# A change to a kernel

A Trainium2 kernel in raw Bass. Each change is traced through the code before it is run; then its result is given, and at the end why.

## The inputs

From the reference program:

~~~python
D_MODEL = 1024
BATCH = 1
SEQ = 256
DEPTH = 2
DEC_BATCH = 1
DEC_SEQ = 512
PAST_LEN = 128
N_MEM = 256
HY_WIDTH = 512
HY_CONV = 3
HY_EMB = 33
HY_BANDS = (HY_EMB - 1) // 2
HY_ORDER = 64
HY_DECAY_TARGET = 1e-2
HY_FAST_PCT = 0.3
HY_SLOW_PCT = 1.5
SSM_WIDTH = 512
SSM_HEAD_DIM = 64
SSM_HEADS = SSM_WIDTH // SSM_HEAD_DIM
SSM_GROUPS = 2
SSM_STATE = 128
SSM_CONV = 5
SSM_CHUNK = 128
BC_WIDTH = SSM_GROUPS * SSM_STATE
XBC_WIDTH = SSM_WIDTH + 2 * BC_WIDTH
MIX_WIDTH = HY_WIDTH + SSM_WIDTH
IN_WIDTH = 3 * HY_WIDTH + SSM_WIDTH + XBC_WIDTH + 2 * SSM_HEADS
XA_HEADS = 4
XA_HEAD_DIM = D_MODEL // XA_HEADS
D_FF = 4 * D_MODEL
EPS = 1e-5
kernel_name = "hyena_ssd_parallel_encoder"
f32 = jnp.float32
~~~

The reference program's inputs, by name, type and shape:

~~~text
x_prompt: float32 [1, 256, 1024]
x_sample: float32 [1, 512, 1024]
mem_prompt: float32 [1, 256, 1024]
mem_sample: float32 [1, 256, 1024]
norm_mix: float32 [2, 1024]
w_in: float32 [2, 1024, 3088]
hy_conv_w: float32 [2, 3, 1536]
hy_conv_b: float32 [2, 1536]
hy_fw1: float32 [2, 33, 64]
hy_fb1: float32 [2, 64]
hy_fw2: float32 [2, 64, 64]
hy_fb2: float32 [2, 64]
hy_fw3: float32 [2, 64, 1024]
hy_fb3: float32 [2, 1024]
hy_sin_freq: float32 [2, 64]
hy_bias: float32 [2, 512]
hy_norm: float32 [2, 512]
ssm_conv_w: float32 [2, 5, 1024]
ssm_conv_b: float32 [2, 1024]
ssm_dt_bias: float32 [2, 2, 8]
ssm_A_log: float32 [2, 2, 8]
ssm_D: float32 [2, 8]
ssm_norm: float32 [2, 512]
w_out: float32 [2, 1024, 1024]
norm_xattn: float32 [2, 1024]
norm_mem: float32 [2, 1024]
w_q: float32 [2, 1024, 1024]
w_kv: float32 [2, 1024, 2048]
w_o: float32 [2, 1024, 1024]
norm_mlp: float32 [2, 1024]
w_up: float32 [2, 1024, 4096]
w_down: float32 [2, 4096, 1024]
norm_final: float32 [1024]
~~~

## The kernel

This version passes the check below. Parts that the changes do not touch are left out, as marked.

~~~python
from contextlib import ExitStack
import numpy as np
import concourse.bass as bass
from concourse import mybir
F32 = mybir.dt.float32
F32R = mybir.dt.float32r
ALU = mybir.AluOpType
ACT = mybir.ActivationFunctionType
AX = mybir.AxisListType
P = 128
DEPTH = 2
D = 1024
KT = D // P
LP, LS = 256, 512
T = LP + LS
TT = T // P
# ... lines 17 to 24 left out
QUARTERS = 4
EPS = 1e-5
# ... lines 27 to 31 left out
C_IN, C_GATE, C_OUT, C_V0, C_K, C_V1, C_O, C_MLP = 0, 20, 24, 32, 36, 44, 48, 56
QUERY = 8
FAST = QUARTERS
CH = C_MLP + 16 * QUARTERS - 8 * FAST
STREAM = CH + QUERY + 8 * FAST
Q_LOADS = C_O // 2
IN_RAW = (QUERY // 2, QUERY // 4)
MLP_LOADS = tuple(C_MLP // 2 + n for n in IN_RAW)
LOADS = tuple(CH // 2 + 2 * FAST + n for n in IN_RAW)
AHEAD = 2
# ... lines 42 to 47 stand in the diff
PAR = {}
for _name, _n in (("g_next", 8), ("g_xa", 8), ("g_mem", 8), ("g_mlp", 8), ("hcw", 36), ("hcb", 12),
                  ("scw", 40), ("scb", 8), ("hbias", 4), ("hnorm", 4), ("snorm", 4), ("fb1", 1),
                  ("fb2", 1), ("freq", 1), ("dtb", 16), ("alog", 16), ("D", 8), ("fw1", 64), ("fw2", 64),
                  ("wdt", 128), ("g_mix", 8)):
    PAR[_name] = _off
    _off += _n
NPAR = _off
CONST = {n: i * P for i, n in enumerate(("ident", "upper", "lower", "maskf", "maskb", "ones"))}
# ... lines 57 to 74 left out
        self.eng, self.sem, self.base, self.n = eng, sem, 0, 0
    def link(self, ins):
        ins.then_inc(self.sem, 1)
        self.n += 1
        self.eng.wait_ge(self.sem, self.base + self.n)
SCRATCH = 4096
def build_trunk(nc, xT, memT, wstream, dft, fw3, params, consts, yT):
    ctx = ExitStack()
    with ctx:
        def sem(name):
            return ctx.enter_context(nc.semaphore(name))
        oF = SCRATCH + 128
        BASE = oF + 12288
        TB = 4 * KT * T
        oX, oA, oB = BASE, BASE + TB, BASE + 3 * TB
# ... lines 90 to 93 left out
        def place(name, shape, off, dt=F32):
            return nc.alloc_sbuf_tensor_at(name, shape, dt, offset=off)
# ... lines 96 to 102 left out
        X = place("X", [P, KT, T], oX)
        A_hi, A_lo = place("A_hi", [P, KT, T], oA, F32R), place("A_lo", [P, KT, T], oA + TB, F32R)
        B_hi, B_lo = place("B_hi", [P, KT, T], oB, F32R), place("B_lo", [P, KT, T], oB + TB, F32R)
        raw = place("raw", [P, AHEAD, D], oRAW)
        whi, wlo = place("whi", [P, 2, D], oHI, F32R), place("wlo", [P, 2, D], oLO, F32R)
# ... lines 108 to 110 left out
        rbc = small("rbc", [P, T])
        acc = small("acc", [P, T + 6])
        sq = small("sq", [P, T + 6])
        rmem_bc = small("rmem_bc", [P, M2])
        stat = small("stat", [P, 4, 8])
        rcol, rmem = small("rcol", [P, 8]), small("rmem", [P, 4])
# ... lines 117 to 120 left out
        oE = (at[0] + 255) // 256 * 256
# ... lines 122 to 158 left out
        dtf = place("dtf", [P, T], oB)
        cbs = sq[:, 0:256].rearrange("p (a b) -> p a b", a=2)
        dtw = place("dtw", [P, 4, 96], oB + 3072)
        dte = dtw[:, 1, :]
        m_hi, m_lo = place("m_hi", [P, KT, M2], oE, F32R), place("m_lo", [P, KT, M2], oE + 16384, F32R)
        mraw = place("mraw", [P, 2, M2], oE + 32768)
        kf = place("kf", [P, KT, M2], oA)
        vt = place("vt", [P, 4, D], oA + 16384)
        qfa = place("qfa", [P, 6, T], oE + 12288)
        qfb = place("qfb", [P, T], oA + 45056)
        prob = [place(f"prob{i}", [P, TT, NMEM], oA + 32768 + 6144 * i) for i in range(2)]
        probT = [place(f"probT{i}", [P, 2, T], oE + 32768 + 6144 * i) for i in range(2)]
        q_last = place("q_last", [P, T], oF)
# ... lines 172 to 178 stand in the diff
        q_prompt = place("q_prompt", [P, 4, LP // 2], oE + 4096)
        itab = place("itab", [P, 3, D], oB + 24576)
        yf = place("yf", [P, 4, T], oB + 36864)
        def combo(i):
            o = oA + 12288 * i if i < 4 else oE + 12288 * (i - 4)
            return tuple(place(f"mlp_{n}{i}", [P, 4, HALF_T], o + 6144 * j, F32R) for j, n in enumerate(("hi", "lo")))
        def query_combo(i, o):
            return tuple(place(f"q_{n}{i}", [P, 4, HALF_T], o + 6144 * j, F32R) for j, n in enumerate(("hi", "lo")))
        Q11, Q21, Q22, QT1, QT2, QT3, QT4 = q_combos = [query_combo(i, o) for i, o in enumerate(
            (oA + 32768, oB, oB + 12288, oE + 32768, oB + 24576, oB + 36864, oE))]
        q_quads = [[place(f"q_quad{i}", [P, HALF_T], o + 6144 + 4608) for i, o in enumerate(
            (oA + 32768, oE + 32768, oB, oB + 12288))], [place(f"q_quad{4 + i}", [P, HALF_T], oE + 16384 * (i // 2) + 1536 * (i % 2)) for i in range(4)]]
        spare = place("spare", [P, 512], oE + 30720)
# ... lines 192 to 232 left out
        G = [ctx.enter_context(nc.psum_tensor(f"G{i}", [P, 1024], F32)) for i in range(2)]
        M = [ctx.enter_context(nc.psum_tensor(f"M{i}", [P, 1024], F32)) for i in range(2)]
        PS, OUT_BANKS = (G[0], G[1], M[0]), (0, 1, 2, 1, 0, 1, 0, 1)
        MB = [M[0][:, 0:512], M[0][:, 512:1024], M[1][:, 0:512], M[1][:, 512:1024]]
        GB = [G[0][:, 0:512], G[0][:, 512:1024], G[1][:, 0:512], G[1][:, 512:1024]]
        def c_(name, a=0, b=P):
            o = CONST[name]
            return cst[:, o + a:o + b]
        def par_(name, i=0, n=1, rows=P):
            o = PAR[name] + i
            return par[0:rows, o:o + n]
        ident = c_("ident")
# ... lines 245 to 247 left out
        raw_in = [sem(f"raw_in{i}") for i in range(AHEAD)]
        ring_in = [sem(f"ring_in{i}") for i in range(2)]
        mem_in = [sem(f"mem_in{i}") for i in range(2)]
        fw3_in, out_done = sem("fw3_in"), sem("out_done")
        hi_done, neg_done, chunk_used = sem("hi_done"), sem("neg_done"), sem("chunk_used")
        half_used = sem("half_used")
        lo_in = [[sem(f"lo_in{s}_{h}") for h in range(2)] for s in range(2)]
        lo_first = sem("first_low_parts")
        psum_free = sem("psum_free")
        v_step = sem("vector_step")
        g_hi = sem("xg_hi")
        sq_done, acc_step = sem("square_done"), sem("acc_step")
        xg_mix = sem("xg_mix")
        st_sum, st_var, st_std, st_rc, st_bc, st_rbc = (sem(n) for n in (
# ... lines 262 to 283 left out
            "ssd_products", "cb_copied", "ssd_exp", "ssd_weights", "ssd_diag"))
        ssd_yf, xw_r, st_mm, h_up, off_mm, off_f, off_add = (sem(n) for n in (
            "ssd_diag_taken", "xw_ready", "state_product", "state_updated", "off_product", "off_taken", "off_added"))
        yg_r, yg_s, ys_v, ys_q, ys_r, ys_n, ys_t, ys_c, ys_hi = (sem(n) for n in (
            "gated_ready", "gated_square", "ssm_var", "ssm_std", "ssm_rcol", "ssm_scaled", "ssm_turned", "ssm_copied", "ssm_hi"))
        m_hid, m_lod = sem("mem_hi_done"), sem("mem_lo_done")
        v_ev = sem("v_evacuated")
# ... lines 291 to 296 stand in the diff
        u_neg = [sem(f"fast_neg{i}") for i in range(3)]
        u_lo = [sem(f"fast_low_in{i}") for i in range(3)]
        u_s = sem("weight_sums")
        u_p1, u_p5, u_v, u_u1, u_c = sem("p1_copied"), sem("p5_copied"), sem("p5_p7_added"), sem("p1_p6_added"), sem("fast_sum")
        u_c11, u_sq, u_h, u_hh, u_hl = (sem(n) for n in ("c11_relu", "c11_square", "fast_hidden", "fast_hidden_hi", "fast_hidden_lo"))
        q_lo, q_ev = sem("query_weight_lo"), sem("query_evacuated")
        NORMS, ROOTS, COLS = 5, 4, 3
        def sc_bank(h, t):
            return (MB if h else GB)[t // 2][:, (t % 2) * 256:(t % 2) * 256 + 256]
        def gate_bank(t):
            return GB[t] if t < 4 else MB[t - 2]
        def tr_bank(i):
            return (GB[0], GB[1], MB[3])[i]
# ... lines 310 to 315 left out
        Z_BANKS = ((GB[2], GB[3]), (GB[0], GB[1]))
        Z_PAIRS = [G[i][:, :].rearrange("p (a b) -> p a b", a=2) for i in (1, 0)]
        INV_SAMPLE = MB
        INV_PROMPT = [GB[2 + j // 2][:, (j % 2) * 256:(j % 2) * 256 + 256] for j in range(4)]
        Y_BANKS = (MB[2], MB[3])
        B_BANKS = (MB[0], MB[1], MB[0])
        def ring_value(L, n):
# ... lines 323 to 328 stand in the diff
            g0 = CONST["g_first"]
            sp.dma_start(raw[:, 0, :], wstream[0]).then_inc(raw_in[0], 16)
            sp.dma_start(cst[:, g0:g0 + KT], consts[:, g0:g0 + KT]).then_inc(s_gain, 16)
            for k in range(KT):
                sp.dma_start(X[:, k, :], xT[k * P:(k + 1) * P, :]).then_inc(x_in[k], 16)
            sp.dma_start(raw[:, 1, :], wstream[1]).then_inc(raw_in[1], 16)
            sp.dma_start(cst[:, 0:g0], consts[:, 0:g0]).then_inc(s_cst, 16)
# ... lines 336 to 338 left out
            def chunks(L, first, number, skipped=0):
                with sp.Fori(0, number // AHEAD) as i:
                    for s in range(AHEAD):
                        c = i * AHEAD + (first + s)
                        sp.wait_ge(hi_done, c * 2 + (L * CH * 2 + 2))
                        sp.dma_start(raw[:, s, :], wstream[c + (L * STREAM + skipped + AHEAD)]).then_inc(raw_in[s], 16)
            for L in range(DEPTH):
                sp.dma_start(ring[0:33, 0, 0:T], dft[N_FEAT][0:33, 0:T]).then_inc(ring_in[0], 16)
                chunks(L, 0, C_GATE + 2)
                sp.wait_ge(psum_free, L * TILES + 20 + 2)
                sp.dma_start(fw3_fwd, fw3[L][0:66, 0:HY]).then_inc(fw3_in, 16)
                sp.dma_start(fw3_bwd, fw3[L][0:66, HY:D]).then_inc(fw3_in, 16)
                sp.dma_start(acc[64:66, 0:T], dft[N_FEAT][64:66, 0:T]).then_inc(fw3_in, 16)
                for k in range(2):
                    c, w = L * CH + C_GATE + 2 + k, L * STREAM + C_GATE + 2 + k
                    if k == 1:
                        sp.wait_ge(chunk_used, L * CH + (C_GATE + 2))
                        for n in range(3):
                            sp.dma_start(win[:, n, :], dft[N_WIN + n]).then_inc(win_in, 16)
                    sp.wait_ge(hi_done, c * 2 + 2)
                    sp.dma_start(raw[:, k, :], wstream[w + AHEAD]).then_inc(raw_in[k], 16)
# ... lines 360 to 369 left out
                for k in range(KT):
                    c = L * CH + C_OUT + k
                    sp.wait_ge(hi_done, c * 2 + 2)
                    sp.dma_start(raw[:, k % AHEAD, :], wstream[L * STREAM + C_OUT + k + AHEAD]).then_inc(raw_in[k % AHEAD], 16)
# ... lines 374 to 384 left out
                def query_raw(p, row, freed):
                    sp.wait_ge(q_lo, freed)
                    sp.dma_start(raw[:, row, :], wstream[first + 2 * p + row]).then_inc(raw_in[row], 16)
                sp.wait_ge(psum_free, L * TILES + T_O + 2)
                sp.wait_ge(chunk_used, L * CH + C_O)
# ... lines 390 to 399 left out
                for q in range(QUARTERS):
# ... lines 401 to 413 left out
                    pair(2, raw, raw_in)
                    pair(3, raw_b, raw_b_in)
                    pair(4, raw, raw_in)
                    for m in range(6 if L == DEPTH - 1 and q == QUARTERS - 1 else 8):
                        c = L * CH + C_MLP + 8 * q + m
                        sp.wait_ge(hi_done, c * 2 + 2)
                        sp.dma_start(raw[:, m % 2, :], wstream[w + 8 + m + AHEAD]).then_inc(raw_in[m % 2], 16)
# ... lines 421 to 430 stand in the diff
                for h in range(2):
# ... lines 432 to 437 stand in the diff
                for c in range(0 if L else AHEAD, C_MLP):
                    low_halves(L, c)
                for q in range(QUARTERS):
                    U, w = (L * FAST + q) * 4, L * STREAM + QUERY + C_MLP + 16 * q
                    def pair_low(p, i):
                        row, col = ((0, 0), (0, 1), (1, 1))[i]
# ... lines 444 to 452 left out
        def _(act):
            def split(s, c, halves=(0, 1)):
                for h in halves:
                    part = slice(h * 512, (h + 1) * 512)
                    act.wait_ge((half_used, chunk_used)[h], c + 1)
                    act.activation(wlo[:, s, part], raw[:, s, part], ACT.Copy, scale=-1.0).then_inc(neg_done, 1)
                    act.activation(whi[:, s, part], raw[:, s, part], ACT.Copy).then_inc(hi_done, 1)
            def high_part(L, c, halves=(0, 1)):
                s = (c + 2) % AHEAD
                load = (c + 2) // AHEAD + (IN_RAW[s] if c + 2 >= C_O else 0)
                act.wait_ge(raw_in[s], 16 * (L * LOADS[s] + load + 1))
                split(s, L * CH + c, halves)
            def gained(m, ready, dst_hi, gain, sq_n, square_first=False):
                act.wait_ge(*ready)
                if not square_first:
                    act.activation(dst_hi[:, m, :], X[:, m, :], ACT.Copy, scale=gain).then_inc(g_hi, 1)
                act.wait_ge(acc_step, sq_n + 1)
                act.activation(sq[:, 0:T], X[:, m, :], ACT.Square).then_inc(sq_done, 1)
                if square_first:
                    act.activation(dst_hi[:, m, :], X[:, m, :], ACT.Copy, scale=gain).then_inc(g_hi, 1)
            def std(value, cols=TT, load=False):
                if load:
                    act.preload_act_table(ACT.Sqrt)
                act.wait_ge(st_var, value)
                act.activation(stat[:, 1, 0:cols], stat[:, 0, 0:cols], ACT.Sqrt).then_inc(st_std, 1)
            def root(value):
                act.wait_ge(st_sum, value)
                act.activation(rbc[:, :], M[1][:, 256:1024], ACT.Sqrt, bias=c_("eps", 0, 1),
                               scale=1.0 / D).then_inc(st_std, 1)
            def first_chunk(s):
                act.wait_ge(raw_in[s], 16)
                for h in range(2):
                    part = slice(h * 512, (h + 1) * 512)
                    act.activation(whi[:, s, part], raw[:, s, part], ACT.Copy).then_inc(hi_done, 1)
            first_chunk(0)
            act.wait_ge(s_gain, 16)
            for m in range(KT):
                act.wait_ge(x_in[m], 16)
                act.activation(A_hi[:, m, :], X[:, m, :], ACT.Copy, scale=c_("g_first", m, m + 1)).then_inc(g_hi, 1)
            first_chunk(1)
            for m in range(KT):
                act.activation(x_sq[:, m, :], X[:, m, :], ACT.Square).then_inc(pre_sq, 1)
            for L in range(DEPTH):
                act.wait_ge(s_par, L * 16 + 16)
                act.activation(negA[:, :], par_("alog", 0, 16), ACT.Exp).then_inc(wdt_h, 1)
                for j in range(20):
# ... lines 499 to 514 left out
                    if j == 2:
                        act.wait_ge(f_arg, L * 2 + 1)
                        act.activation(acc[0:64, 0:T], acc[0:64, 0:T], ACT.Sin).then_inc(f_sin, 1)
# ... lines 518 to 686 left out
                for m in range(16):
# ... lines 688 to 703 left out
                    if m in (3, 15):
# ... lines 705 to 708 left out
                        for t in range(4):
                            act.activation(vt[:, t, h * 512:(h + 1) * 512], MB[t], ACT.Copy,
                                           scale=rmem[:, t:t + 1]).then_inc(v_ev, 1)
                def exps(h):
                    for i in range(3):
# ... lines 714 to 716 left out
                        for t in (2 * i, 2 * i + 1):
                            act.activation(prob[h % 2][:, t, :], sc_bank(h, t), ACT.Exp, bias=stat[:, 2, t:t + 1],
                                           scale=1.0 / 16.0, accum_out=stat[:, 3, t:t + 1]).then_inc(p_exp, 1)
                for i in range(28):
                    p, n = divmod(i, 7)
                    bank = (GB, MB)[p % 2]
# ... lines 723 to 765 left out
                def pair_neg(q, p, i):
# ... lines 767 to 769 left out
                    act.activation(w_low[i][:, :], quad(p, row, col), ACT.Copy, scale=-1.0).then_inc(u_neg[i], 1)
                def weight_high(q, j):
# ... lines 772 to 780 left out
                    act.activation(whi[:, s, part], src, ACT.Copy).then_inc(u_hi, 1)
                def square(m):
                    act.wait_ge(psum_free, L * TILES + (T_O + m + 3))
                    act.wait_ge(acc_step, L * 24 + (8 + m) + 1)
                    act.activation(sq[:, 0:T], X[:, m, :], ACT.Square).then_inc(sq_done, 1)
# ... lines 786 to 792 left out
                act.wait_ge(half_used, L * CH + C_O + 7)
# ... lines 794 to 796 left out
                act.wait_ge(chunk_used, L * CH + C_O + 7)
                weight_high(0, 1)
                pair_neg(0, 0, 2)
                act.wait_ge(half_used, L * CH + C_O + 8)
                weight_high(0, 2)
                act.wait_ge(chunk_used, L * CH + C_O + 8)
# ... lines 803 to 805 left out
                def fast_up(q):
                    U0 = (L * FAST + q) * 4
                    for i in range(28):
                        U, n = U0 + i // 7, i % 7
                        bank = (GB, MB)[i // 7 % 2]
# ... lines 811 to 813 left out
                        else:
                            s, part = part_of(i)
                            if i % 2 == 0:
                                act.wait_ge(raw_in[s], 16 * (L * LOADS[s] + MLP_LOADS[s] + 6 * q + 2 + 1))
                            act.activation(wlo[:, s, part], raw[:, s, part], ACT.Copy, scale=-1.0).then_inc(neg_done, 1)
                            act.activation(whi[:, s, part], raw[:, s, part], ACT.Copy).then_inc(hi_done, 1)
                        if n in (0, 5, 6) and i < 21:
                            pair_neg(q, i // 7 + 1, n // 3 if n < 6 else 2)
                        if n == 0:
                            act.wait_ge(u_c, 3 * U + 1)
                            act.activation(p_one, bank[0][:, 0:HALF_T], ACT.Copy).then_inc(u_p1, 1)
                        if n == 1:
                            act.activation(p_five, bank[1][:, 0:HALF_T], ACT.Copy).then_inc(u_p5, 1)
                        if n == 4:
                            act.activation(h_buf[1], bank[0][:, 0:HALF_T], ACT.Relu).then_inc(u_c11, 1)
                            act.wait_ge(u_c11, U + 4 * (L + 1) + 1)
                            act.activation(h_buf[1], h_buf[1], ACT.Square).then_inc(u_sq, 1)
                            act.wait_ge(u_sq, U + 1)
                        if n >= 3:
                            k, half, buf, ready = ((1, 1, 0, 1), (0, 0, 1, None), (0, 1, 0, 2), (1, 0, 1, 3))[n - 3]
                            if ready is not None:
# ... lines 835 to 853 stand in the diff
                            gained(m, (psum_free, L * TILES + (TILES - 8 + m + 3)), A_hi, par_("g_next", m), L * 24 + (16 + m), True)
                        if m < 6 or last:
                            first = MLP_LOADS[s] + 6 * q + 2
                            act.wait_ge(raw_in[s], 16 * (L * LOADS[s] + first + (m + 2) // 2 + 1))
                            split(s, c + m, (1,) if last and m == 7 else (0, 1))
                        else:
                            for i in ((0, 1), (2,))[m - 6]:
                                pair_neg(q + 1, 0, i)
                            for h in range(2):
                                act.wait_ge((half_used, chunk_used)[h], c + m + 1)
                                weight_high(q + 1, 2 * s + h)
                        if last and m < 7:
# ... lines 866 to 873 stand in the diff
            if n:
                pe.wait_ge(cb_c, L * 12 + n)
                pe.wait_ge(ssd_e, L * 24 + 2 * n)
            else:
                pe.wait_ge(wide_r, L * 2 + 2)
                pe.wait_ge(tab_r, L * 3 + 3)
                pe.wait_ge(x_c, L * 9 + 6)
# ... lines 881 to 913 left out
        def _(pe):
            mm, turn = pe.matmul, pe.transpose
# ... lines 916 to 919 left out
            def half_in(c, s, h):
                pe.wait_ge(hi_done, c * 2 + (h + 1))
                if isinstance(c, int) and c < AHEAD:
                    pe.wait_ge(lo_first, 2 * s + h + 1)
                else:
                    pe.wait_ge(lo_in[s][h], c * 8 - 8 * s)
            def tile(c, slot, t, tp, src, ready=None, hook=None, cols=HALVES, ks=(0, KT), hook_at=None, aside=False, only=None):
                if ks[0] == 0:
                    pe.wait_ge(psum_free, t + 1)
                for k in range(*ks):
# ... lines 930 to 933 left out
                    if ready is not None and ready[0] is u_hl:
                        pe.wait_ge(u_hl, ready[1] + k // 2 * 4 + 3 + k % 2)
                    elif ready is not None:
                        pe.wait_ge(ready[0], ready[1] + (k + 1))
                    w_hi, w_lo = (w[:, slot, k * P:(k + 1) * P] for w in (whi, wlo))
                    if aside:
                        w_hi, w_lo = (w[:, k * P:(k + 1) * P] for w in (wxh, wxl))
# ... lines 941 to 955 left out
            def stat_sum(cols=TT, squares=acc, bank=MB[0]):
                for t in range(cols):
                    last = mm(bank[:, t:t + 1], squares[:, t * P:(t + 1) * P], c_("ones", 0, 1), start=True, stop=True)
                last.then_inc(st_sum, 1)
# ... lines 960 to 963 left out
            def stat_bcast(value, r, cols=TT, dst=M[1][:, 256:1024]):
                pe.wait_ge(st_rc, value)
                for t in range(cols):
                    last = mm(dst[:, t * P:(t + 1) * P], r[:, t:t + 1].to_broadcast([P, P]), ident,
                              start=True, stop=True)
                last.then_inc(st_bc, 1)
            for L in range(DEPTH):
# ... lines 971 to 1242 left out
                out_tile(0, (4, 8), (y_rdy, L * 8), only="low")
                out_tile(1, (4, 8), only="low")
# ... lines 1245 to 1279 left out
                for j in range(28):
                    p, n = divmod(j, 7)
                    Q, V, bank = L * 4 + p, L * 20 + p, (GB, MB)[p % 2]
# ... lines 1283 to 1297 left out
                    for k in range(4):
                        w = part.start + k * P
                        w_hi, w_lo = whi[:, s, w:w + P], wlo[:, s, w:w + P]
# ... lines 1301 to 1352 left out
                def mlp_sum():
                    pe.wait_ge(acc_step, L * 24 + 17)
                    pe.wait_ge(u_c, L * FAST * 12 + 13)
                    stat_rows()
                def down(q):
                    for m in range(8):
                        tile(L * CH + C_MLP + 8 * q + m, m % 2, L * TILES + T_MLP + 8 * q + m, m % 2, xb,
                             (u_hl, 16 * (L * FAST + q)) if m == 0 else None, mlp_sum if q == 0 and m == 0 else None, hook_at=(6,))
                def fast_up(q):
                    U0 = (L * FAST + q) * 4
                    for p in range(4):
                        U, bank = U0 + p, (GB, MB)[p % 2]
                        V = U + 4 * (L + 1)
                        for n, (src, b) in enumerate(((B11, 0), (T1, 1), (T3, 3), (T2, 2), (B21, 0), (B22, 1), (T4, 3))):
                            j = 7 * p + n
                            s, part = part_of(j)
                            if p == 0 and n == 0:
                                pe.wait_ge(psum_free, L * TILES + T_MLP + 8 * q + 1)
                                pe.wait_ge(c_lo, L * 56 + 28 + 21)
                            if p == 0 and n == 2:
                                pe.wait_ge(psum_free, L * TILES + T_MLP + 8 * q + 2)
# ... lines 1374 to 1382 left out
                            out = bank[b][:, 0:HALF_T]
                            for k in range(4):
                                if q == 0 and p == 0 and k == 3:
                                    pe.wait_ge(c_lo, L * 56 + 28 + 21 + n + 1)
                                w = part.start + k * P
                                w_hi, w_lo = whi[:, s, w:w + P], wlo[:, s, w:w + P]
                                if n in (0, 4, 6):
                                    w_lo = w_low[n // 3][:, k * P:(k + 1) * P]
                                mm(out, w_hi, src[0][:, k, :], start=(n < 4 and k == 0), stop=False, skip_group_check=n > 3)
                                mm(out, w_hi, src[1][:, k, :], start=False, stop=False, skip_group_check=n > 3)
                                last = mm(out, w_lo, src[0][:, k, :], start=False, stop=(k == 3), skip_group_check=n > 3)
# ... lines 1394 to 1407 stand in the diff
            link = ch.link
            tt, ts, stt = dve.tensor_tensor, dve.tensor_scalar, dve.scalar_tensor_tensor
            def f(ap):
                return ap.bitcast(F32)
            def variance(value, cols=TT, scale=1.0 / D, bank=MB[0]):
                dve.wait_ge(st_sum, value)
                ts(stat[:, 0, 0:cols], bank[:, 0:cols], scale, EPS, ALU.mult, ALU.add).then_inc(st_var, 1)
            def over_root(n, spreads):
                dve.wait_ge(st_std, n)
                dve.reciprocal(rbc[:, :], rbc[:, :]).then_inc(st_rbc, 1)
                dve.wait_ge(st_rbc, spreads)
            def one_over(root, value, r, cols=TT):
                dve.wait_ge(st_std, root)
                dve.reciprocal(r[:, 0:cols], stat[:, 1, 0:cols]).then_inc(st_rc, 1)
                dve.wait_ge(st_rc, value)
# ... lines 1423 to 1425 left out
            def add_square(n, m):
                dve.wait_ge(sq_done, n + 1)
                if m == 0:
                    dve.tensor_copy(acc[:, 0:T], sq[:, 0:T]).then_inc(acc_step, 1)
                else:
                    tt(acc[:, 0:T], acc[:, 0:T], sq[:, 0:T], ALU.add).then_inc(acc_step, 1)
                dve.wait_ge(acc_step, n + 2)
            def residual(c, t, tp, m, scaled=False, dst=None, gain=None, ready=None, n_hi=None, n_sq=None, square_first=False):
                dve.wait_ge(chunk_used, c + 1)
                dve.wait_ge(psum_free, t + 2)
                out = PS[tp][:, AT:AT + T]
                if scaled:
                    link(tt(scaled_out[:, :], out, rbc[:, :], ALU.mult))
                    out = scaled_out[:, :]
                tt(X[:, m, :], X[:, m, :], out, ALU.add).then_inc(psum_free, 1)
                if dst is None:
                    return
                dve.wait_ge(psum_free, t + 3)
                if square_first:
                    add_square(n_sq, m)
                dve.wait_ge(g_hi, n_hi + 1)
                stt(out=dst[1][:, m, :], in0=X[:, m, :], scalar=gain, in1=f(dst[0][:, m, :]),
                    op0=ALU.mult, op1=ALU.subtract).then_inc(ready, 1)
                if not square_first:
                    add_square(n_sq, m)
            dve.memset(stat[:, 0, :], 0.0).then_inc(psum_free, 1)
            dve.memset(stat[:, 1, :], 0.0).then_inc(psum_free, 1)
            dve.memset(stat[:, 2, :], 0.0).then_inc(u_c, 1)
            dve.memset(wdt2[:, :, 1, :], 0.0).then_inc(wdt_z, 1)
            dve.wait_ge(psum_free, 2)
            def first_low(s):
                for h in range(2):
                    part = slice(h * 512, (h + 1) * 512)
                    dve.wait_ge(hi_done, 2 * s + h + 1)
                    tt(wlo[:, s, part], raw[:, s, part], f(whi[:, s, part]), ALU.subtract).then_inc(lo_first, 1)
# ... lines 1461 to 1466 left out
            for m in range(1, KT):
# ... lines 1468 to 1471 left out
                else:
                    ins.then_inc(acc_step, 1)
                    dve.wait_ge(acc_step, 1)
            dve.wait_ge(s_cst, 32)
            for L in range(DEPTH):
                dve.wait_ge(s_par, L * 16 + 16)
                dve.wait_ge(wdt_h, L + 1)
                tt(wdt2[:, :, 0, :], par_("wdt", 0, 128).rearrange("p (k c) -> p k c", k=KT),
                   par_("g_mix", 0, KT).rearrange("p (k c) -> p k c", c=1).to_broadcast([P, KT, 16]), ALU.mult).then_inc(wdt_l, 1)
# ... lines 1481 to 1484 left out
                def conv(j, i, taps, w, bias, dst, unpadded=None):
                    dve.wait_ge(chunk_used, L * CH + (j + 1))
# ... lines 1487 to 1812 left out
                def query_low(j):
                    p, n = divmod(j, 7)
                    Q, V = L * 4 + p, L * 20 + p
# ... lines 1816 to 1873 left out
                for i in range(28):
                    p, n = divmod(i, 7)
                    V, bank = L * 20 + p, (GB, MB)[p % 2]
# ... lines 1877 to 1931 left out
                def weight_low(q, j):
                    U, (p, n) = (L * FAST + q) * 4, divmod(j, 7)
                    V = U + 4 * (L + 1) + p
# ... lines 1935 to 1945 left out
                    if n in (1, 2, 3, 5):
                        dve.wait_ge(u_hi, 7 * V + n + 1)
                        src = a21 if n == 1 else a11
                        tt(wlo[:, s, part], src, f(whi[:, s, part]), ALU.subtract).then_inc(u_dlo, 1)
# ... lines 1950 to 1955 left out
                for m in range(KT):
# ... lines 1957 to 1960 left out
                    dve.wait_ge(psum_free, L * TILES + (T_O + m + 3))
# ... lines 1962 to 1966 left out
                def fast_up(q):
                    U0 = (L * FAST + q) * 4
                    for i in range(28):
                        U, n = U0 + i // 7, i % 7
                        V = U + 4 * (L + 1)
                        bank = (GB, MB)[i // 7 % 2]
                        def hidden(h):
                            dve.wait_ge(u_c, 3 * U + h + 1)
                            buf = h_buf[h // 3]
                            stt(out=buf, in0=buf, scalar=0.0, in1=buf, op0=ALU.max, op1=ALU.mult).then_inc(u_h, 1)
                        def hidden_low(k, half, buf, order):
                            dve.wait_ge(u_hh, 4 * U + order + 1)
                            where = (slice(None), 2 * (i // 7) + k, slice(half * HALF_T, (half + 1) * HALF_T))
                            tt(B_lo[where], h_buf[buf], f(B_hi[where]), ALU.subtract).then_inc(u_hl, 1)
                        if n in (2, 3, 5, 6):
                            dve.wait_ge(u_mm, 7 * (U0 + 4 * (L + 1)) + i + 1)
                        if n == 2:
                            dve.wait_ge(u_p5, V + 1)
                            tt(v_sum, p_five, bank[3][:, 0:HALF_T], ALU.add).then_inc(u_v, 1)
                        if n == 3:
                            tt(p_one, p_one, bank[2][:, 0:HALF_T], ALU.add).then_inc(u_u1, 1)
                            dve.wait_ge(u_u1, V + 1)
                            if U:
                                dve.wait_ge(u_hl, 4 * U - 1)
                            tt(h_buf[0], p_one, v_sum, ALU.add).then_inc(u_c, 1)
                            hidden(1)
                        if n == 5:
                            dve.wait_ge(u_hl, 4 * U + 1)
                            tt(h_buf[0], p_one, bank[1][:, 0:HALF_T], ALU.add).then_inc(u_c, 1)
                            hidden(2)
                        if n == 6:
                            dve.wait_ge(u_hl, 4 * U + 2)
                            tt(h_buf[1], p_one, bank[3][:, 0:HALF_T], ALU.add).then_inc(u_c, 1)
# ... lines 2000 to 2004 left out
                def correction():
                    dve.wait_ge(st_sum, L * NORMS + 5)
                    link(ts(scaled_out[:, :], M[1][:, 256:1024], 1.0 / D, EPS, ALU.mult, ALU.add))
                    link(tt(scaled_out[:, :], scaled_out[:, :], rbc[:, :], ALU.mult))
                    link(tt(scaled_out[:, :], scaled_out[:, :], rbc[:, :], ALU.mult))
                    link(dve.reciprocal(rbc[:, :], scaled_out[:, :]))
                def mlp_down(q):
                    c, t = L * CH + C_MLP + 8 * q, L * TILES + T_MLP + 8 * q
                    if q == 0:
                        correction()
                    for m in range(8):
                        if q < QUARTERS - 1 and m == 6:
                            weight_low(q + 1, 0)
# ... lines 2018 to 2047 stand in the diff
def rows_of(w):
    return w.reshape(4, 2, P, 512).transpose(0, 2, 1, 3).reshape(4, P, D)
def weight_stream(i):
    out = []
    for n in range(DEPTH):
        w_in, w_kv, up, down = i["w_in"][n], i["w_kv"][n], i["w_up"][n], i["w_down"][n]
# ... lines 2054 to 2058 left out
        out += list(rows_of(w_kv[:, D:D + 512])) + list(tiles_of(w_kv[:, 0:D])) + list(rows_of(w_kv[:, D + 512:]))
# ... lines 2060 to 2149 left out
def dft_stream():
# ... lines 2151 to 2154 left out
    for length, t0 in ((LP, 0), (LS, 2)):
# ... lines 2156 to 2164 left out
        low, high = np.log(1e-2) / 1.5, np.log(1e-2) / 0.3
# ... lines 2166 to 2215 left out
def kernel(**inputs):
# ... lines 2217 to 2230 left out
    yT = nc.dram_tensor("yT", (D, T), F32, kind="ExternalOutput").ap()
# ... lines 2232 to 2235 left out
~~~

## The check

Each version is built for the chip and then run in the instruction-level simulator with its race detector on. The run must end, and the outputs must be finite and agree with the reference within bounds. A version can fail by a data race, a semaphore race, a deadlock, NaN or inf, wrong values, a read of memory that it has not written, or a refusal by the build. The simulator fills memory that was never written with NaN and refuses most reads of bytes that still belong to an earlier tile.

## Change 1, to the kernel above

~~~diff
--- before.py
+++ after.py
@@ -42,6 +42,11 @@
 T_IN, T_OUT, T_K, T_O, T_MLP = 0, 20, 28, 36, 44
 TILES = T_MLP + 64 - 8 * FAST
 HALF_T = T // 2
+LATER = (T // 3, T)
+FIRST = (0, T // 3)
+PARTS = [(m, LATER) for m in range(KT)] + [(m, FIRST) for m in range(KT)]
+LAST_DOWN = (DEPTH - 1) * CH + C_MLP + 8 * (QUARTERS - 1)
+END_X, END_SQ, END_ACC = DEPTH * TILES - 6, DEPTH * 24 - 8, DEPTH * 24 - 7
 N_FEAT, N_WIN, N_FWD, N_INV = 0, 1, 4, 8
 DFT = N_INV + 3
 _off = 0
@@ -172,7 +177,9 @@
         p_one, p_five = (place(n, [P, HALF_T], oF + 4096 + 1536 * i)[:, :] for i, n in enumerate(("p_one", "p_five")))
         b12, b12_b11 = (place(n, [P, HALF_T], oF + 7168 + 1536 * i)[:, :] for i, n in enumerate(("b12", "b12_b11")))
         scaled_out = place("scaled_out", [P, T], oF + 7168)
-        outs = place("outs", [P, KT, T], oB)
+        outs = place("outs", [P, KT, T], oE)
+        end_hi = [place(f"end_hi{i}", [P, D], oA + 8192 * i, F32R) for i in range(KT - AHEAD)]
+        end_lo = [place(f"end_lo{i}", [P, D], oA + 8192 * i + 4096, F32R) for i in range(KT - AHEAD)]
         mem_sq, mem_acc = rbc[:, 0:M2], rmem_bc[:, :]
         x_sq = place("x_sq", [P, KT, T], oB)
         q_sample = place("q_sample", [P, 4, LS // 2], oE)
@@ -291,6 +298,7 @@
         sc_mm, sc_max, p_exp, p_nrm, p_t, p_tc, o_mm, o_hi, o_lo = (sem(n) for n in (
             "scores", "score_max", "prob_exp", "prob_ready", "prob_turned", "prob_copied", "o_product", "o_hi", "o_ready"))
         out_r = sem("out_ready")
+        part_mm = sem("part_product")
         c_src, c_hi, c_lo = sem("combination_ready"), sem("combination_hi"), sem("combination_lo")
         raw_b_in = [sem(f"raw_b_in{i}") for i in range(2)]
         u_mm, u_hi, u_dlo = (sem(n) for n in ("fast_product", "fast_hi", "fast_lo"))
@@ -323,6 +331,10 @@
             if n == N_FEAT:
                 return L * 48 + 16
             return L * (48 if n % 2 == 0 else 32) + 16 * ((n - N_FWD) // 2 + (2 if n % 2 == 0 else 1))
+        def end_bank(i):
+            return GB[(2, 0, 3, 1)[i % 4]][:, 0:512 if i < KT else T // 3]
+        def end_spread(part):
+            return MB[2] if part is LATER else MB[0][:, 0:T // 3]
         block = ctx.enter_context(nc.Block())
         @block.sync
         def _(sp):
@@ -421,10 +433,10 @@
                 if L < DEPTH - 1:
                     sp.wait_ge(xg_mix, L * KT + 2 * KT)
                     sp.dma_start(par[:, :], params[L + 1]).then_inc(s_par, 16)
-            for k in range(KT):
-                sp.wait_ge(out_r, k + 1)
-                sp.dma_start(yT[k * P:(k + 1) * P, :], outs[:, k, :]).then_inc(out_done, 16)
-            sp.wait_ge(out_done, KT * 16)
+            for i, (k, (a, b)) in enumerate(PARTS):
+                sp.wait_ge(out_r, i + 1)
+                sp.dma_start(yT[k * P:(k + 1) * P, a:b], outs[:, k, a:b]).then_inc(out_done, 16)
+            sp.wait_ge(out_done, 2 * KT * 16)
         @block.gpsimd
         def _(pool):
             def low_halves(L, c):
@@ -432,6 +444,8 @@
                     part = slice(h * 512, (h + 1) * 512)
                     pool.wait_ge(neg_done, 2 * (L * CH + c - AHEAD) + h + 1)
                     low = wxl[:, part] if c == C_OUT + 2 else wlo[:, c % 2, part]
+                    if L * CH + c >= LAST_DOWN + AHEAD:
+                        low = end_lo[L * CH + c - LAST_DOWN - AHEAD][:, part]
                     pool.dma_start(low, wstream[stream(L, c)][:, part],
                                    accum_op=ALU.add).then_inc(lo_in[c % 2][h], 16)
             for L in range(DEPTH):
@@ -835,19 +849,39 @@
                                 act.wait_ge(u_h, 3 * U + ready)
                             act.activation(B_hi[:, 2 * (i // 7) + k, half * HALF_T:(half + 1) * HALF_T], h_buf[buf],
                                            ACT.Copy).then_inc(u_hh, 1)
+                def end_chunk(m):
+                    s = m % 2
+                    act.wait_ge(raw_in[s], 16 * (L * LOADS[s] + MLP_LOADS[s] + 6 * (QUARTERS - 1) + 2 + m // 2 + 1))
+                    for h in range(2):
+                        part = slice(h * 512, (h + 1) * 512)
+                        act.activation(end_lo[m - AHEAD][:, part], raw[:, s, part], ACT.Copy, scale=-1.0).then_inc(neg_done, 1)
+                        act.activation(end_hi[m - AHEAD][:, part], raw[:, s, part], ACT.Copy).then_inc(hi_done, 1)
+                def end_square(i):
+                    m, (a, b) = PARTS[i]
+                    act.wait_ge(psum_free, END_X + i + 1)
+                    if i:
+                        act.wait_ge(acc_step, END_ACC + i)
+                    act.activation(sq[:, a:b], X[:, m, a:b], ACT.Square).then_inc(sq_done, 1)
+                def end_root(n, t0, t1):
+                    act.wait_ge(st_var, DEPTH * COLS + n)
+                    act.activation(stat[:, 1, t0:t1], stat[:, 0, t0:t1], ACT.Sqrt).then_inc(st_std, 1)
+                def mlp_end():
+                    for m in range(AHEAD, 5):
+                        end_chunk(m)
+                    for i in range(KT):
+                        end_square(i)
+                        if i < 3:
+                            end_chunk(5 + i)
+                    end_square(KT)
+                    end_root(1, 2, TT)
+                    for i in range(KT + 1, 2 * KT):
+                        end_square(i)
+                    end_root(2, 0, 2)
                 def mlp_down(q):
                     c = L * CH + C_MLP + 8 * q
                     for m in range(8):
                         s = m % 2
                         last = q == QUARTERS - 1
-                        if last and L == DEPTH - 1:
-                            if m < 6:
-                                act.wait_ge(raw_in[s], 16 * (L * LOADS[s] + MLP_LOADS[s] + 6 * q + 2 + (m + 2) // 2 + 1))
-                                split(s, c + m)
-                            act.wait_ge(psum_free, L * TILES + (TILES - 8 + m + 3))
-                            act.wait_ge(acc_step, L * 24 + (16 + m) + 1)
-                            act.activation(sq[:, 0:T], X[:, m, :], ACT.Square).then_inc(sq_done, 1)
-                            continue
                         if last and m == 7:
                             act.wait_ge(raw_in[s], 16 * (L * LOADS[s] + MLP_LOADS[s] + 6 * q + 2 + (m + 2) // 2 + 1))
                             split(s, c + m, (0,))
@@ -866,8 +900,10 @@
                             gained(m, (psum_free, L * TILES + (TILES - 8 + m + 3)), A_hi, par_("g_next", m), L * 24 + (16 + m))
                 for q in range(QUARTERS):
                     fast_up(q)
-                    mlp_down(q)
-            std(DEPTH * COLS + 1)
+                    if L == DEPTH - 1 and q == QUARTERS - 1:
+                        mlp_end()
+                    else:
+                        mlp_down(q)
         def blocks(pe, L, n):
             t, g = n // 2, n % 2
             tk = slice(t * P, (t + 1) * P)
@@ -1394,14 +1430,52 @@
                             last.then_inc(u_mm, 1)
                     pe.wait_ge(u_c11, U0 + 4 * (L + 1) + 3)
                     pe.wait_ge(u_c, 3 * U0 + 10)
+                def end_sums(bank, squares, t0, t1):
+                    for t in range(t0, t1):
+                        last = mm(bank[:, t:t + 1], squares[:, t * P:(t + 1) * P], c_("ones", 0, 1), start=True, stop=True)
+                    last.then_inc(st_sum, 1)
+                def end_bcast(n, part):
+                    pe.wait_ge(st_rc, DEPTH * COLS + n)
+                    for j, t in enumerate(range(part[0] // P, part[1] // P)):
+                        last = mm(end_spread(part)[:, j * P:(j + 1) * P], rcol[:, t:t + 1].to_broadcast([P, P]), ident,
+                                  start=True, stop=True)
+                    last.then_inc(st_bc, 1)
+                def end_part(i):
+                    m, (a, b) = PARTS[i]
+                    c = LAST_DOWN + m
+                    if i >= 4:
+                        pe.wait_ge(psum_free, END_X + i - 3)
+                    for k in range(KT):
+                        if k in (0, 4) and i < KT:
+                            half_in(c, m % 2, k // 4)
+                        if i == 0:
+                            pe.wait_ge(u_hl, 16 * (L * FAST + QUARTERS - 1) + k // 2 * 4 + 3 + k % 2)
+                        if (i, k) == (KT + 1, 4):
+                            pe.wait_ge(acc_step, END_ACC + KT)
+                            end_sums(MB[0], acc, 2, TT)
+                        if (i, k) == (KT + 2, 4):
+                            end_bcast(1, LATER)
+                        if (i, k) == (2 * KT - 1, 6):
+                            pe.wait_ge(acc_step, END_ACC + 2 * KT - 1)
+                            end_sums(MB[1], acc, 0, 2)
+                        if m < AHEAD:
+                            w_hi, w_lo = (w[:, m, k * P:(k + 1) * P] for w in (whi, wlo))
+                        else:
+                            w_hi, w_lo = (w[m - AHEAD][:, k * P:(k + 1) * P] for w in (end_hi, end_lo))
+                        mm(end_bank(i), w_hi, B_hi[:, k, a:b], start=(k == 0), stop=False)
+                        mm(end_bank(i), w_hi, B_lo[:, k, a:b], start=False, stop=False)
+                        last = mm(end_bank(i), w_lo, B_hi[:, k, a:b], start=False, stop=(k == KT - 1))
+                    last.then_inc(part_mm, 1)
                 for q in range(QUARTERS):
                     fast_up(q)
-                    down(q)
-            pe.wait_ge(acc_step, DEPTH * 24)
-            stat_sum()
-            pe.wait_ge(sq_done, DEPTH * 24)
-            stat_sum(TT, sq, MB[1])
-            stat_bcast(DEPTH * COLS + 1, rcol)
+                    if L < DEPTH - 1 or q < QUARTERS - 1:
+                        down(q)
+                if L == DEPTH - 1:
+                    for i in range(2 * KT):
+                        end_part(i)
+                    pe.wait_ge(sq_done, END_SQ + 2 * KT)
+                    end_sums(MB[3], sq, 0, 2)
+                    end_bcast(2, FIRST)
         @block.vector
         def _(dve):
             ch = Chain(dve, v_step)
@@ -2018,30 +2092,68 @@
                         if q < QUARTERS - 1 and m == 7:
                             weight_low(q + 1, 1)
                             weight_low(q + 1, 2)
-                        if q == QUARTERS - 1 and L == DEPTH - 1:
-                            residual(c + m, t + m, m % 2, m, True)
-                            if m < KT - 1:
-                                add_square(L * 24 + 16 + m, m)
-                        elif q == QUARTERS - 1:
+                        if q == QUARTERS - 1:
                             residual(c + m, t + m, m % 2, m, True, xa, par_("g_next", m), xg_mix,
                                      L * 8 + (8 + m), L * 24 + (16 + m), m == 7)
                         else:
                             residual(c + m, t + m, m % 2, m, True)
                     if q < QUARTERS - 1:
                         weight_low(q + 1, 3)
+                def end_add(i):
+                    m, (a, b) = PARTS[i]
+                    dve.wait_ge(part_mm, i + 1)
+                    if i:
+                        dve.wait_ge(psum_free, END_X + i)
+                    link(tt(scaled_out[:, a:b], end_bank(i), rbc[:, a:b], ALU.mult))
+                    tt(X[:, m, a:b], X[:, m, a:b], scaled_out[:, a:b], ALU.add).then_inc(psum_free, 1)
+                def end_squares(i):
+                    m, (a, b) = PARTS[i]
+                    dve.wait_ge(sq_done, END_SQ + i + 1)
+                    if m == 0:
+                        dve.tensor_copy(acc[:, a:b], sq[:, a:b]).then_inc(acc_step, 1)
+                    else:
+                        tt(acc[:, a:b], acc[:, a:b], sq[:, a:b], ALU.add).then_inc(acc_step, 1)
+                    dve.wait_ge(acc_step, END_ACC + i + 1)
+                def end_over(n, t0, t1):
+                    dve.wait_ge(st_std, DEPTH * ROOTS + n)
+                    dve.reciprocal(rcol[:, t0:t1], stat[:, 1, t0:t1]).then_inc(st_rc, 1)
+                def out_part(i):
+                    k, (a, b) = PARTS[i]
+                    stt(out=outs[:, k, a:b], in0=X[:, k, a:b], scalar=par_("g_next", k), in1=end_spread(PARTS[i][1]),
+                        op0=ALU.mult, op1=ALU.mult).then_inc(out_r, 1)
+                def mlp_end():
+                    for i in range(KT):
+                        end_add(i)
+                        end_squares(i)
+                    outs_beside = {3: (0,), 4: (1, 2), 5: (3, 4), 6: (5, 6), 7: ()}
+                    for m in range(KT):
+                        end_add(KT + m)
+                        if m == 3:
+                            dve.wait_ge(st_bc, DEPTH * COLS + 1)
+                        for k in outs_beside.get(m, ()):
+                            out_part(k)
+                        if m < KT - 1:
+                            end_squares(KT + m)
+                        if m == 1:
+                            dve.wait_ge(st_sum, DEPTH * NORMS + 1)
+                            ts(stat[:, 0, 2:TT], MB[0][:, 2:TT], 1.0 / D, EPS, ALU.mult, ALU.add).then_inc(st_var, 1)
+                            end_over(1, 2, TT)
+                    out_part(KT - 1)
+                    dve.wait_ge(st_sum, DEPTH * NORMS + 2)
+                    link(ts(stat[:, 2, 0:2], MB[1][:, 0:2], 1.0 / D, EPS, ALU.mult, ALU.add))
+                    dve.wait_ge(st_sum, DEPTH * NORMS + 3)
+                    stt(out=stat[:, 0, 0:2], in0=MB[3][:, 0:2], scalar=1.0 / D, in1=stat[:, 2, 0:2],
+                        op0=ALU.mult, op1=ALU.add).then_inc(st_var, 1)
+                    end_over(2, 0, 2)
+                    dve.wait_ge(st_bc, DEPTH * COLS + 2)
+                    for i in range(KT, 2 * KT):
+                        out_part(i)
                 for q in range(QUARTERS):
                     fast_up(q)
-                    mlp_down(q)
-            dve.wait_ge(st_sum, DEPTH * NORMS + 1)
-            link(ts(stat[:, 2, 0:TT], MB[0][:, 0:TT], 1.0 / D, EPS, ALU.mult, ALU.add))
-            dve.wait_ge(st_sum, DEPTH * NORMS + 2)
-            stt(out=stat[:, 0, 0:TT], in0=MB[1][:, 0:TT], scalar=1.0 / D, in1=stat[:, 2, 0:TT],
-                op0=ALU.mult, op1=ALU.add).then_inc(st_var, 1)
-            one_over(DEPTH * ROOTS + 1, DEPTH * COLS + 1, rcol)
-            dve.wait_ge(st_bc, DEPTH * COLS + 1)
-            for k in range(KT):
-                stt(out=outs[:, k, :], in0=X[:, k, :], scalar=par_("g_next", k), in1=M[1][:, 256:1024],
-                    op0=ALU.mult, op1=ALU.mult).then_inc(out_r, 1)
+                    if L == DEPTH - 1 and q == QUARTERS - 1:
+                        mlp_end()
+                    else:
+                        mlp_down(q)
 def tiles_of(w):
     k, m = w.shape
     return w.reshape(k // P, P, m // P, P).transpose(2, 1, 0, 3).reshape(m // P, P, k)
~~~

### Trace

1. The diff, in order.
- Constants: T=768, so LATER=(256,768) and FIRST=(0,256). PARTS has 16 entries, LATER for m=0..7 and then FIRST for m=0..7. CH=88 and TILES=76, giving LAST_DOWN=88+56+24=168, END_X=146, END_SQ=40, END_ACC=41.
- Placement: `outs` moves to oE (24576 B). New `end_hi` and `end_lo`, six each of 4096 B, alternate from oA.
- New semaphore `part_mm`; helpers `end_bank` (GB[2],GB[0],GB[3],GB[1]) and `end_spread` (MB[2], or MB[0] columns 0:256).
- Sync: 16 output DMAs, final wait 256.
- Pool: low parts of chunks 170..175 go to `end_lo`.
- ACT: `end_chunk`, `end_square`, `end_root`, `mlp_end` replace the last down and `std`.
- PE: `end_sums`, `end_bcast`, `end_part` replace the last `down(q)` and the tail.
- DVE: `end_add`, `end_squares`, `end_over`, `out_part`, `mlp_end` replace the last residuals and the tail.

2. Baselines. The last eight tiles were t=144..151, and `residual` waits for `t + 2` = 146 before its add, so `psum_free` is 146 = END_X at entry. Squares per layer are 24, with 16 before the last down, so `sq_done` is 24+16=40 = END_SQ. `acc_step` starts at 1, giving 41 = END_ACC. The removed `std(DEPTH * COLS + 1)` waited for 7 on `st_var`, met by the removed final `stt`; entry is therefore 6. The constants agree.

3. Space and reuse. `end_lo[5]` ends at 5*8192+4096+4096=49152 B past oA, exactly the two A tensors (2*24576). Does `end_chunk(2)` overwrite `combo(0..3)` while PE still reads them? ACT's last `fast_up` copy waits `u_h` for ready=3. That follows DVE's third `u_c`, which follows `dve.wait_ge(u_mm, ... + i + 1)` with i=27. All 28 products are therefore complete, and this closes. `outs` at oE covers combos 4 and 5, written only after `st_bc`, later than those products. B_hi/B_lo stay intact for PE.

4. Raw loads. `end_chunk(m)` waits for index `m // 2 + 1`. The old code for the same chunk, with its m smaller by 2, waited `(m + 2) // 2 + 1`, which is equal. Sync reloads raw after `hi_done >= c * 2 + 2`, and `end_chunk` still raises `hi_done` twice per chunk, after its negative copy. Closed. The last eight chunks no longer raise `half_used` or `chunk_used`; the removed `split` and `residual` calls were their printed waiters.

5. Low parts. Chunk 170 goes to `end_lo[0]`, 175 to `end_lo[5]`; PE reads `w[m - AHEAD]`, the same index. All use `lo_in[c % 2][h]`. Is only one DMA per semaphore in flight? Formerly `split` waited `half_used` or `chunk_used`, so PE had already seen the earlier low part. `end_chunk(2)`, `(3)` and `(4)` wait only for `raw_in`. Pool waits only for `neg_done`, so low 170 and low 172 may both be outstanding on `lo_in[0][0]`. PE waits there for 170*8=1360. The Trainium skill's DMA page says two DMAs in flight sharing one semaphore can satisfy a wait before the earlier one has landed, and that the queue does not order them. Nothing printed orders low 170's completion before low 172's issue. This is a possible semaphore race; pool lines 444 to 452 are left out.

6. PE banks. Before part 0, PE waits `u_c` 3*U0+10 and `u_c11` for the third product group, so the GB readers of p=2 are finished. Part i>=4 waits `psum_free` END_X+i-3, the add of part i-4, which used the same bank. Part 4 waits 147, the add of part 0. Part 15 waits 158, the add of part 11. Sums and spreads are in MB, away from the running products. MB[0] sums are read before `st_var`; FIRST's spread into MB[0] follows the second `st_rc`. Widths are 512 and 256 fp32, at most one bank.

7. First pass, ACT against DVE. DVE i=0 adds, raising `psum_free` to 147; ACT squares, raising `sq_done` to 41; DVE copies to acc, `acc_step` 42. At i=7, `sq_done` is 48 and `acc_step` 49. ACT's chunks 5, 6 and 7 lie between squares 0..3, and their raw loads depend on earlier `hi_done` only. PE parts 5, 6 and 7 need these chunks, which need squares 0, 1 and 2 only. No cycle here.

8. Second pass, m=0. DVE `end_add(8)` needs part 8; `psum_free` becomes 155. ACT `end_square(8)` waits for 146+8+1=155 and `acc_step` 49, then raises `sq_done` to 49. DVE `end_squares(8)` waits for 49 and passes, raising `acc_step` to 50.

9. Second pass, m=1. PE part 9 at k=4 waits `acc_step >= END_ACC + KT` = 49, which is met, emits the column sums and completes `part_mm` 10. DVE `end_add(9)` raises `psum_free` to 156. Which instruction comes next on DVE? The order printed is:
`if m < KT - 1: end_squares(KT + m)`
and only then
`if m == 1:` with `ts(stat[:, 0, 2:TT], ...).then_inc(st_var, 1)`.
So DVE first runs `dve.wait_ge(sq_done, END_SQ + i + 1)` with i=9, a wait for 50.

10. Who raises `sq_done` to 50? ACT's tenth square, `end_square(9)`. ACT's order is `end_square(KT)`, `end_root(1, 2, TT)`, then `for i in range(KT + 1, 2 * KT): end_square(i)`. `end_root(1, ...)` runs `act.wait_ge(st_var, DEPTH * COLS + n)`, a wait for 7, while `st_var` is 6. The seventh increment is the `ts` of step 9, behind DVE's wait for 50. ACT waits for DVE's `st_var`; DVE waits for ACT's `sq_done`. Can another increment break the circle? The only remaining producers are `end_square` on ACT, and on DVE this `ts` and the later `stt`, both behind the wait. The Trainium skill describes each engine as having its own instruction stream, and ScalarE and VectorE as strict FIFO, so neither passes its wait. The circle does not depend on timing.

11. Consequences. PE reaches part 10 at k=4 and `end_bcast(1, LATER)` waits for `st_rc`, which never comes. Sync waits for `out_r` 1, also never raised. The whole kernel stands.

12. Remaining places. `out_part` reads one PSUM input plus SBUF, which is legal. `end_add` also has one PSUM input. The output waits 16 DMAs * 16 = 256, matching `2 * KT * 16`. The tail sums (MB[1] after `acc_step` 56, MB[3] after `sq_done` 56) match 15 additions and 16 squares. No other certain fault is visible.

13. Weighing. The circle between `end_root(1, 2, TT)` and `end_squares(9)` is certain on every schedule. The shared `lo_in` semaphore of step 5 lies earlier in time, and a strict detector could name it first, though it depends on overlap and on left-out pool lines. The forecast is that the run stops with ACT at `st_var >= 7` and DVE at `sq_done >= 50`; the semaphore race ranks second.

Verdict before the run: it deadlocks (chance of passing: 3 in 100).

### Result

The version failed with a semaphore race.

~~~text
SemaphoreRace: Pool (I-1791) increments semaphore 125:lo_in0_0 from 1344 to 1360 and is not ordered after PE (I-19314)'s wait for it >= 1344, which can be met by Pool (I-1783) (incremented it to 1344) and also by this update: on hardware the wait may pass after either.
~~~

## Trying a fix

Step 5 found it: `lo_in0_0` is `lo_in[0][0]`, 1344 is PE's wait for chunk 168, and Pool's update to 1360 is chunk 170's. Pool must first wait for chunk c-2's count, for both slots and halves. The hidden circle of steps 9 and 10 is mended too.

~~~diff
--- before.py
+++ after.py
@@ -446,4 +446,5 @@
                     low = wxl[:, part] if c == C_OUT + 2 else wlo[:, c % 2, part]
                     if L * CH + c >= LAST_DOWN + AHEAD:
+                        pool.wait_ge(lo_in[c % 2][h], (L * CH + c - AHEAD) * 8 - 8 * (c % 2))
                         low = end_lo[L * CH + c - LAST_DOWN - AHEAD][:, part]
                     pool.dma_start(low, wstream[stream(L, c)][:, part],
@@ -874,6 +875,7 @@
                             end_chunk(5 + i)
                     end_square(KT)
+                    end_square(KT + 1)
                     end_root(1, 2, TT)
-                    for i in range(KT + 1, 2 * KT):
+                    for i in range(KT + 2, 2 * KT):
                         end_square(i)
                     end_root(2, 0, 2)
~~~

Each late low part is issued only after the previous one on its semaphore has landed, so its increment follows those that PE counted. The awaited counts are 1344, 1360 and 1376 on both slots, all raised by earlier Pool DMAs. ACT's square 9 needs `psum_free` 156 and `acc_step` 50, both raised before DVE waits for `sq_done` 50, so the circle opens. The remaining risk is a reuse of space in left-out lines; a pass is likely. Chance of passing: 82 in 100.

The patched version passed the check.

The check passes with both hunks in place; neither was run alone, nor the version on a chip. Pool's wait cures the race, but it lets only one low part be in flight on each of the four semaphores once the late low parts begin. "Pool must first wait" is too strong: a semaphore of its own for each late low part would also cure this race, if the kernel had that many semaphores to spare. "Step 5 found it" holds for the mechanism; that step named low 170 and low 172.

## Why change 1 failed

For a wait for at least a count, an increment that it did not count is safe when it is ordered after the wait, or after the increments that the wait counted. The old `split` gave the first order through PE's `half_used` and `chunk_used`. The patch gives the second.

The second fault has its own rule: two engines that each wait for an increment that comes only behind the other's wait never move.

A chip is exposed too. The Trainium skill's DMA page says that with two DMAs in flight on one semaphore, early engine completions of the second can pass the wait before the first has landed, and reports stale partitions on trn2.

The trace in hindsight. Step 13 went wrong. It ranked the race second because it "depends on overlap", although the checker judges missing order and part 0 comes well before part 9.

Step 5 had the mechanism but chose low 170 and low 172, with a wait for 1360. Recomputing `c * 8 - 8 * s` for chunk 168, the first part, beside an `end_chunk(2)` that waits only for `raw_in`, would have shown the earlier pair.

The circle in steps 9 and 10 follows from the code, but the race stopped the first check before it. The patched version lacks it, because ACT now runs `end_square(KT + 1)` before `end_root(1, 2, TT)`. No run showed the circle by itself.

To carry over. When fresh buffers let a kernel drop its "slot used" waits, check whether those waits also kept a later DMA's increment behind the consumer's wait on a shared semaphore, starting with the first chunk that crosses from the old slots to the new. Rank such a missing order by when it is first met, not by how likely the overlap seems.
